# A change to a kernel

A Trainium2 kernel in Tile for eight cores. Each change is traced through the code before it is run; then its result is given, and at the end why.

## The inputs

From the reference program:

~~~python
D_MODEL = 1024
BATCH = 1
SEQ = 512
DEPTH = 2
GRID_W = 64
CTX_LEN = 256
HEAD_DIM = 64
ROPE_BASE = 10000.0
NORM_EPS = 1e-6
NEG_INF = -1e30
Q_BLOCK = 128
DIFF_HEADS = 4
DIFF_WIDTH = DIFF_HEADS * 2 * HEAD_DIM
NA_HEADS = 8
NA_WIDTH = NA_HEADS * HEAD_DIM
NA_MAX_ROWS = 8
NA_COLS = 16
AB_Q_COLS = DIFF_WIDTH + NA_WIDTH
AB_IN = 3 * DIFF_WIDTH + 3 * NA_WIDTH
AB_OUT = DIFF_WIDTH + NA_WIDTH
GQA_HEADS = 16
GQA_KV_HEADS = 4
GQA_GROUP = GQA_HEADS // GQA_KV_HEADS
SWA_WINDOW = 128
C_Q_COLS = GQA_HEADS * HEAD_DIM
C_KV_COLS = GQA_KV_HEADS * HEAD_DIM
C_IN = C_Q_COLS + 2 * C_KV_COLS
FFN_HIDDEN = (8 * D_MODEL + 3 * 256 - 1) // (3 * 256) * 256
N_EVEN = (DEPTH + 1) // 2
N_ODD = DEPTH // 2
kernel_name = "hybrid_diffattn_natten_swa_prefix_trunk"
_drawn_inputs = setup_float32
def setup_float32(seed: int = 0) -> dict:
    key = jax.random.key(0)
    ks = jax.random.split(key, 19)
    nrm = lambda k, shape, std: jax.random.normal(k, shape, jnp.float32) * std
    D = D_MODEL
    return {
        'x': nrm(ks[0], (BATCH, SEQ, D), 1.0),
        'c': nrm(ks[1], (BATCH, D), 1.0),
        'ctx': nrm(ks[2], (BATCH, CTX_LEN, D), 1.0),
        'c_ctx': nrm(ks[3], (D,), 1.0),
        'ada_w': nrm(ks[4], (DEPTH, D, 6 * D), 0.5 * D ** -0.5),
        'ada_b': nrm(ks[5], (DEPTH, 6 * D), 0.02),
        'norm_g': 1.0 + nrm(ks[6], (DEPTH, 2, D), 0.01),
        'w_in_ab': nrm(ks[7], (N_EVEN, D, AB_IN), D ** -0.5),
        'w_out_ab': nrm(ks[8], (N_EVEN, AB_OUT, D), AB_OUT ** -0.5),
        'diff_lambda': nrm(ks[9], (N_EVEN, 4, HEAD_DIM), 0.1),
        'diff_sub_g': 1.0 + nrm(ks[10], (N_EVEN, 2 * HEAD_DIM), 0.01),
        'na_rpb': nrm(ks[11], (N_EVEN, NA_HEADS, 2 * NA_MAX_ROWS - 1, 2 * NA_COLS - 1), 0.1),
        'w_in_c': nrm(ks[12], (N_ODD, D, C_IN), D ** -0.5),
        'w_out_c': nrm(ks[13], (N_ODD, C_Q_COLS, D), C_Q_COLS ** -0.5),
        'attn_sinks': nrm(ks[14], (N_ODD, GQA_HEADS), 0.5),
        'ffn_w1': nrm(ks[15], (DEPTH, D, FFN_HIDDEN), D ** -0.5),
        'ffn_w3': nrm(ks[16], (DEPTH, D, FFN_HIDDEN), D ** -0.5),
        'ffn_w2': nrm(ks[17], (DEPTH, FFN_HIDDEN, D), FFN_HIDDEN ** -0.5),
        'final_g': 1.0 + nrm(ks[18], (D,), 0.01),
    }
def setup_float32(seed=0):
    import zlib
    import numpy as np
    out = dict(_drawn_inputs(seed))
    spreads = {}
    factors = {'norm_g': 8.0,
     'diff_lambda': 8.0,
     'diff_sub_g': 21.95,
     'na_rpb': 8.0,
     'attn_sinks': 8.0,
     'final_g': 32.686}
    for name, (base, spread) in spreads.items():
        noise = np.random.default_rng([zlib.crc32(name.encode()), seed]).standard_normal(out[name].shape)
        drawn = base * np.exp(spread * noise) if base else spread * noise
        out[name] = jnp.asarray(drawn.astype(out[name].dtype))
    for name, factor in factors.items():
        out[name] = (out[name] * factor).astype(out[name].dtype)
    return out
def setup_inputs():
    return {k: jnp.asarray(v).astype(jnp.bfloat16) for k, v in setup_float32(0).items()}
~~~

## The kernel

This version passes the check below. Parts that the changes do not touch are left out, as marked.

~~~python
import math
import ml_dtypes
import numpy as np
import concourse.bass as bass
from concourse import mybir
from concourse.kernels.custom_comms.mesh import (
    tile_mesh_allgather_device,
    tile_mesh_alltoall_device,
)
AF = mybir.ActivationFunctionType
OP = mybir.AluOpType
AX = mybir.AxisListType
F32, F16, BF = mybir.dt.float32, mybir.dt.float16, mybir.dt.bfloat16
F32R = mybir.dt.float32r
CORES = ("core_a", "core_b", "hbm")
G = [list(range(8))]
EPS = 1e-6
NEG = -1e30
NX, NC_, NT = 512, 256, 768
LAM_INIT = 0.8 - 0.6 * math.exp(0.0)
HID = 352
KROWS = (128, 128, 96)
def input_shard_spec():
    return {
        "ada_w": (None, CORES, None),
        "c": (None, CORES),
        "c_ctx": (CORES,),
        "na_rpb": (None, CORES, None, None),
        "attn_sinks": (None, CORES),
        "ffn_w1": (None, None, CORES),
        "ffn_w3": (None, None, CORES),
    }
# ... lines 33 to 46 left out
def _na_mask():
    qc = np.arange(64)
    cs = np.clip(qc - 8, 0, 48)
    kc = np.arange(64)
    ok = (kc[None, :] >= cs[:, None]) & (kc[None, :] < cs[:, None] + 16)
    m = np.where(ok, 0.0, NEG).astype(np.float32)
    return np.concatenate([m, m], 0)
XR = {"x1_x": "xr0", "x2_0x": "xr1", "x3": "xr0", "x2_1x": "xr1"}
SHUF = [(i ^ 16) for i in range(32)]
def kernel(tc, ins, outs):
    nc = tc.nc
    V, S, P, T = nc.vector, nc.scalar, nc.gpsimd, nc.tensor
    dma = nc.sync.dma_start
    pid = nc.sync.partition_id()
# ... lines 61 to 74 left out
    ) as psB, tc.tile_pool(
        name="dr", bufs=1, space=bass.MemoryType.DRAM
    ) as dr, tc.manual_schedule():
        def big(name="S"):
            return psA.tile([128, 1024], F32, name=name, tag="S")
        def bank(name, shape, dt=F32):
            return psB.tile(shape, dt, name=name, tag="B")
        def run(gen):
            for _ in gen:
                pass
        def warm(n):
            ps = bank("warm", [128, 512])
            for _ in range(n):
                T.matmul(ps[:], lhsT=onesb, rhs=cbf[:, 0:512], start=True, stop=True)
        class Queue:
            def __init__(self):
                self.q = []
            def add(self, *gens):
                self.q.extend(gens)
            def step(self):
                while self.q:
                    try:
                        next(self.q[0])
                        return
                    except StopIteration:
                        self.q.pop(0)
            def drain(self):
                while self.q:
                    run(self.q.pop(0))
        bulk = []
        def after(inst, other):
            tc.add_manual_dep(
                inst.ins,
                other.ins.name,
                mybir.DependencyInfo(
                    mybir.DependencyClass.Sync, mybir.DependencyReason.DATA
                ),
                reason="paced load",
            )
        def ld(out, in_, gap=3, gate=None):
            d = dma(out=out, in_=in_)
            if gate is not None:
                after(d, gate)
            if len(bulk) >= gap:
                after(d, bulk[-gap])
            bulk.append(d)
        sdma = S.dma_start
        ccol = sb.tile([128, 2], BF, name="ccol")
        sdma(out=ccol[:, 0:1], in_=ins["c"].rearrange("a b -> b a"))
        sdma(out=ccol[:, 1:2], in_=ins["c_ctx"].rearrange("(a b) -> a b", b=1))
        cbf = sb.tile([128, 576], BF, name="cbf")
# ... lines 126 to 133 left out
        par1 = sb.tile([128, 128], BF, name="par1")
        par2 = sb.tile([9, 128], BF, name="par2")
        adaA = sb.tile([128, 2048], BF, name="adaA", tag="adaA")
        ld(adaA[:], ins["ada_w"][0, :, 0:2048])
        xtok = sb.tile([128, 6, 1024], BF, name="xtok", tag="A")
# ... lines 139 to 154 left out
        Wt = sb.tile([128, 8, 448], BF, name="Wt", tag="Wt")
        win = ins["w_in_ab"][0].rearrange("(t p) c -> p t c", p=128)
        for dst, off in ((0, 0), (64, 1024), (128, 512), (192, 2048), (384, 2560)):
# ... lines 158 to 163 left out
        rope = sb.tile([128, 1024], F32, name="rope")
        ld(rope[:], d_rope[:, :])
        cosT, sinT = rope[:, 0:512], rope[:, 512:1024]
        idh = sb.tile([128, 128], F16, name="idh")
        dma(out=idh[:], in_=d_h[:, :])
        rpb = dr.tile([64, 640], BF, name="rpb")
        zpad = sb.tile([64, 640], BF, name="zpad", tag="gsc")
# ... lines 171 to 177 left out
        lam = sb.tile([128, 256], BF, name="lam")
# ... lines 179 to 182 left out
        own = sb.tile([96, 1024], BF, name="own", tag="own")
# ... lines 184 to 186 left out
        TT = sb.tile([128, 14, 64], BF, name="TT")
# ... lines 188 to 197 left out
        adaB = sb.tile([128, 4096], BF, name="adaB", tag="adaBC")
        for i in range(2):
            ld(adaB[:, i * 2048 : i * 2048 + 2048], ins["ada_w"][0, :, 2048 + i * 2048 : 4096 + i * 2048])
        def load_wout(l, gate=None):
            w = sb.tile([128, 8, 1024], BF, name=f"wout{l}", tag="wout")
            src = ins["w_out_ab" if l == 0 else "w_out_c"][0].rearrange(
                "(t p) d -> p t d", p=128
            )
            for i in range(0, 8, 2):
                ld(w[:, i : i + 2], src[:, i : i + 2], 2, gate)
            return w
        def load_w13(l):
            w = sb.tile([128, 2, 8, HID], BF, name=f"w13_{l}", tag="w13")
            for k, nm in enumerate(("ffn_w1", "ffn_w3")):
                src = ins[nm][l].rearrange("(t p) d -> p t d", p=128)
                for i in range(0, 8, 4):
                    ld(w[:, k, i : i + 4], src[:, i : i + 4], 3)
            return w
        def load_w2(l, ts, gate=None):
            src = ins["ffn_w2"][l].rearrange("(r j) d -> j r d", r=8)
            for t in ts:
                w = sb.tile([128, 8, 1024], BF, name=f"w2_{l}_{t}", tag="ABC"[t])
                for i in range(0, 8, 2):
                    ld(
                        w[0 : KROWS[t], i : i + 2],
                        src[t * 128 : t * 128 + KROWS[t], i : i + 2],
                        2,
                        gate,
                    )
                w2[l][t] = w
        sink = sb.tile([1, 2], BF, name="sink")
# ... lines 229 to 232 left out
        eps = sb.tile([128, 1], F32, name="eps")
        V.memset(eps[:], EPS)
        th = sb.tile([128, 2], F32, name="th")
        S.activation(th[:], ccol[:], AF.Exp, scale=-1.0)
        sc = sb.tile([128, 2], F32, name="sc")
# ... lines 238 to 240 left out
        s4 = sb.tile([128, 4], F16, name="s4")
        V.tensor_copy(s4[:, 0:2], sc[:])
        V.tensor_tensor(s4[:, 2:4], sc[:], s4[:, 0:2], OP.subtract)
        def mods_send(w, nm, name):
            ps = bank("mod_ps", [128, 2, nm, 2])
            for m in range(nm):
                T.matmul(
                    ps[:, :, m, :],
                    lhsT=w[:, m * 128 : (m + 1) * 128],
                    rhs=s4[:].rearrange("p (h x) -> p h x", h=2),
                    start=True,
                    stop=True,
                )
                if m % 8 == 7:
                    yield
            part = sb.tile([128, 4 * nm], F32, name=f"modp_{name}", tag="modp")
            V.tensor_copy(part[:], ps[:].rearrange("p h m x -> p (h m x)"))
            allp = sb.tile([128, 8, 4 * nm], F32, name=f"moda_{name}", tag="moda")
            tile_mesh_allgather_device(
                tc, allp[:], part[:], "R p f -> S p R f", replica_groups=G, stream="m"
            )
            mod_parts[name] = allp
            yield
        def mods_recv(m0, nm, l, name):
            allp = mod_parts[name]
            out = sb.tile([128, nm, 2], F32, name=f"mod_{name}")
            b = PT1[:, l * 48 + m0 : l * 48 + m0 + nm]
            av = allp[:].rearrange("p r (h m x) -> p m x r h", h=2, x=2)
            for lo in range(0, nm, 16):
                sl = slice(lo, lo + 16)
                for x in range(2):
                    V.tensor_reduce(
                        out[:, sl, x], av[:, sl, x], axis=AX.XY, op=OP.add
                    )
                V.tensor_tensor(
                    out[:, sl],
                    out[:, sl],
                    b[:, sl].unsqueeze(2).to_broadcast([128, 16, 2]),
                    OP.add,
                )
                yield
            mod_out[name] = out
        mod_parts, mod_out = {}, {}
        def gscale(mod, m, l, n, name):
            g = sb.tile([128, 8, 2], F32, name=f"gs_{name}")
            V.scalar_tensor_tensor(
                g[:],
                mod[:, m : m + 8, :],
                1.0,
                PT1[:, 96 + (l * 2 + n) * 8 : 104 + (l * 2 + n) * 8]
                .unsqueeze(2)
                .to_broadcast([128, 8, 2]),
                OP.add,
                OP.mult,
            )
            return g
        I32 = mybir.dt.int32
        def rsqrt(out, ps, n, mul, tg):
            v = wk.tile([128, n], F32, name="rv", tag="rv" + tg, bufs=1)
# ... lines 300 to 306 left out
            t = wk.tile([128, n], F32, name="rn", tag="rn" + tg, bufs=1)
# ... lines 308 to 314 left out
        def rsqrt_act(out, ps, n, mul, tg):
            v = wk.tile([128, n], F32, name="rv", tag="rv" + tg, bufs=1)
            S.activation(v[:], ps, AF.Ln, scale=mul, bias=eps[:])
            S.activation(out, v[:], AF.Exp, scale=-0.5)
            yield
        xT = sb.tile([128, 8, NT], BF, name="xT", tag="C")
        junk = sb.tile([128, 1024], BF, name="junk", tag="qk")
        junk2 = sb.tile([128, 1024], BF, name="junk2", tag="m1")
        ssc = sb.tile([128, 6], F32, name="ssc")
        PT1 = sb.tile([128, 128], F32, name="PT1")
        PT2 = sb.tile([128, 9], F32, name="PT2")
        onesr_ = sb.tile([128, 128], F32, name="onesr_")
        for i, t in enumerate((4, 5, 0, 1, 2, 3)):
# ... lines 328 to 352 left out
            if i == 3:
# ... lines 354 to 356 left out
                shA = sb.tile([128, 8, 2], F16, name="shA")
                V.tensor_copy(shA[:], modA[:, 0:8, :])
        def xTk(k, lo, hi):
            return xT[:, k, lo:hi]
        Wmt = sb.tile([128, 2, 8, 448], F16, name="Wmt", tag="B")
# ... lines 362 to 365 left out
        rC = sb.tile([128, 6], F32, name="rC")
# ... lines 367 to 385 left out
        qk = sb.tile([128, NT], F32, name="qk", tag="qk")
        m1 = sb.tile([128, NT], F32, name="m1", tag="m1")
        m2 = sb.tile([128, NT], F32, name="m2")
        qb = sb.tile([128, 2, 2], F32, name="qb")
        def qk_proj(i, xc):
            lo, hi = ((0, 512), (512, 768))[xc]
            ps = bank("qkp", [128, hi - lo])
            for k in range(8):
                T.matmul(
                    ps[:],
                    lhsT=Wm[xc][:, k, i * 128 : (i + 1) * 128],
                    rhs=xTk(k, lo, hi),
                    start=k == 0,
                    stop=k == 7,
                )
            return ps, lo, hi
        def qk_evac(mm, ps, lo, hi):
            V.tensor_tensor(mm[:, lo:hi], ps[:], rB[:, lo:hi], OP.mult)
        warm(4)
        p_dx = qk_proj(0, 0)
        run(rg)
        dg = sb.tile([128, 6, 128], F32, name="dg", tag="m1")
# ... lines 408 to 424 left out
        rB = sb.tile([128, NT], F32, name="rB")
        S.copy(rB[:], ssb[:, 0:NT])
        qbp = bank("qbp", [128, 2, 2])
        for i in range(2):
            for k in range(8):
# ... lines 430 to 437 left out
        qbr = sb.tile([128, 2], F32, name="qbr")
        V.stream_shuffle(qbr[:], qb[:, 0, :], SHUF)
        qk_evac(m1, *p_dx)
        Aq = sb.tile([128, NT], F16, name="Aq", tag="Aq")
        Bk = sb.tile([128, NT], F16, name="Bk", tag="Bk")
        Ck = sb.tile([128, NT], F16, name="Ck")
        def split(lo, hi):
            S.copy(Bk[64:128, lo:hi], qk[64:128, lo:hi])
            S.copy(Aq[0:64, lo:hi], qk[0:64, lo:hi])
            V.tensor_tensor(
                Ck[64:128, lo:hi], qk[64:128, lo:hi], Bk[64:128, lo:hi], OP.subtract
            )
            V.tensor_copy(Bk[0:64, lo:hi], Bk[64:128, lo:hi])
            V.tensor_copy(Ck[0:64, lo:hi], Ck[64:128, lo:hi])
            V.tensor_tensor(
                Aq[64:128, lo:hi], qk[0:64, lo:hi], Aq[0:64, lo:hi], OP.subtract
            )
        qn = sb.tile([128, NT], F16, name="qn", tag="qn")
        kn = sb.tile([128, NT], F16, name="kn", tag="kn")
        P.memset(qn[64:128, :], 0.0)
        P.memset(kn[64:128, :], 0.0)
        osc = sb.tile([128, 8, 64], F16, name="osc")
        P.memset(osc[64:128, :, 32:64], 0.0)
        TB = TT
        P.tensor_tensor(
            TB[:], TT[:], namask.unsqueeze(1).to_broadcast([128, 14, 64]), OP.add
        )
        def na_qk(xc, lo, hi):
            for o, r0 in ((qn, 0), (kn, 64)):
                S.activation(
                    o[0:64, lo:hi],
                    m2[r0 : r0 + 64, lo:hi],
                    AF.Identity,
                    bias=qb[r0 : r0 + 64, 1, xc : xc + 1],
                )
        shf = sb.tile([128, 512], F32, name="shf", tag="xr0")
        V.stream_shuffle(shf[:], m1[:, 0:512], SHUF)
        t1 = sb.tile([128, 512], F32, name="t1", tag="xr1")
        V.scalar_tensor_tensor(t1[:], m1[:, 0:512], qb[:, 0, 0:1], cosT, OP.add, OP.mult)
        V.scalar_tensor_tensor(shf[:], shf[:], qbr[:, 0:1], sinT, OP.add, OP.mult)
        V.tensor_tensor(qk[:, 0:512], t1[:], shf[:], OP.add)
        p_dc = qk_proj(0, 1)
        vb = sb.tile([128, 2, 192], F32, name="vb")
        vbp = bank("vbp", [128, 2, 192])
        for xc in range(2):
            for k in range(8):
# ... lines 484 to 489 left out
                )
        S.copy(vb[:], vbp[:])
        Vt = sb.tile([128, 6, 192], F16, name="Vt")
        def v_proj(t):
            xc = 1 if t >= 4 else 0
            ps = bank("vps", [128, 192])
            for k in range(8):
                T.matmul(
                    ps[:],
                    lhsT=xTk(k, t * 128, (t + 1) * 128),
                    rhs=Wm[xc][:, k, 256:448],
                    start=k == 0,
                    stop=k == 7,
                )
            vt = wk.tile([128, 192], F32, name="vt", tag="vt")
            S.activation(vt[:], ps[:], AF.Copy, scale=rC[:, t : t + 1])
            P.tensor_tensor(Vt[:, t, :], vt[:], vb[:, xc, :], OP.add)
        qk_evac(m1, *p_dc)
        for t in range(3):
            v_proj(t)
        split(0, 512)
        S.activation(qk[:, 512:768], m1[:, 512:768], AF.Identity, bias=qb[:, 0, 1:2])
        split(512, 768)
        for t in range(3, 6):
            v_proj(t)
        def na_proj():
            p_nx = qk_proj(1, 0)
            yield
            qk_evac(m2, *p_nx)
            p_nc = qk_proj(1, 1)
            yield
            qk_evac(m2, *p_nc)
            na_qk(0, 0, 512)
            yield
            na_qk(1, 512, 768)
            yield
        bg = Queue()
        def attention(tiles, heat=0):
            n = len(tiles)
            st = [None] * n
            def scores(i):
                st[i] = {"s": tiles[i][0]()}
            def first(i):
                parts, s, d = tiles[i][1], st[i]["s"], st[i]
                d["nm"] = wk.tile([128, 2], F32, name="nm", tag="nm", bufs=4)
                d["l"] = wk.tile([128, 2], F32, name="l", tag="l", bufs=4)
                d["p"] = wk.tile([128, 768], F16, name="p", tag="p", bufs=3)
                if len(parts) == 1:
                    lo, hi = parts[0]
                    V.tensor_reduce(
                        d["nm"][:, 0:1], s[:, lo:hi], axis=AX.X, op=OP.max, negate=True
                    )
                else:
                    lo, hi = parts[0][0], parts[-1][1]
                    V.tensor_reduce(
                        d["nm"][:],
                        s[:, lo:hi].rearrange("p (a b) -> p a b", a=2),
                        axis=AX.X,
                        op=OP.max,
                        negate=True,
                    )
                o = 0
                for z, (lo, hi) in enumerate(parts):
                    S.activation(
                        d["p"][:, o : o + hi - lo],
                        s[:, lo:hi],
                        AF.Exp,
                        bias=d["nm"][:, z : z + 1],
                        accum_out=d["l"][:, z : z + 1],
                    )
                    o += hi - lo
            def second(i):
                parts, nkt, d = tiles[i][1], tiles[i][2], st[i]
                m = len(parts)
                r = wk.tile([128, 2], F32, name="r", tag="r", bufs=4)
                V.reciprocal(r[:, 0:m], d["l"][:, 0:m])
                w = nkt * 128 // m
                p = d["p"]
                for z in range(m):
                    sl = slice(z * w, (z + 1) * w)
                    V.tensor_scalar_mul(p[:, sl], p[:, sl], r[:, z : z + 1])
                ps = bank("pT", [128, nkt, 128], F16)
                for k in range(nkt):
                    T.transpose(ps[:, k, :], p[:, k * 128 : (k + 1) * 128], idh[:])
                d["pt"] = wk.tile([128, 6, 128], F16, name="pt", tag="pt", bufs=3)
                S.copy(d["pt"][:, 0:nkt, :], ps[:])
            scores(0)
            fin = [None] * n
            for i in range(n + 3):
                if 0 <= i - 3 < n and fin[i - 3]:
                    fin[i - 3]()
                if i + 1 < n:
                    scores(i + 1)
                if i < n:
                    first(i)
                bg.step()
                if heat and i < n:
                    warm(heat)
                if 0 <= i - 2 < n:
                    fin[i - 2] = tiles[i - 2][3](st[i - 2]["pt"])
                bg.step()
                if 0 <= i - 1 < n:
                    second(i - 1)
                bg.step()
        def a2a(src, shape, dt, name, stream, tag=None):
            dst = sb.tile(shape, dt, name=name, tag=tag or name)
            tile_mesh_alltoall_device(tc, dst[:], src[:], replica_groups=G, stream=stream)
            return dst
        def score(out, prods):
            for z, (l, r) in enumerate(prods):
                T.matmul(out, lhsT=l, rhs=r, start=z == 0, stop=z == len(prods) - 1)
        def pause(n):
            for _ in range(n):
                yield
        recv = {}
        def c_tile(j):
            q = slice(512 + j * 128, 640 + j * 128)
            def scores():
                s = big()
                score(s[:, 0:256], ((Aq[:, q], Bk[:, 512:768]), (Aq[:, q], Ck[:, 512:768])))
                score(s[:, 256:512], ((qn[:, q], kn[:, 512:768]),))
                return s
            def values(pt):
                ops = bank("ops", [128, 2, 128])
                for z, (c0, c1) in enumerate(((0, 128), (128, 192))):
                    M = c1 - c0
                    for y in range(2):
                        T.matmul(
                            ops[0:M, z, :],
                            lhsT=Vt[:, 4 + y, c0:c1],
                            rhs=pt[:, 2 * z + y, :],
                            start=y == 0,
                            stop=y == 1,
                        )
                def fin():
                    for z, M in enumerate((128, 64)):
                        V.tensor_copy(
                            osc[0:M, 4 * j : 4 * j + 4, 32 * z : 32 * z + 32],
                            ops[0:M, z, :].rearrange("p (a b) -> p a b", a=4),
                        )
                    if j == 1:
                        rc = a2a(osc, [128, 8, 64], F16, "orc", "c")
                        recv["Dc"], recv["Nc"] = rc[:, :, 0:32], rc[0:64, :, 32:64]
                return fin
            return scores, ((0, 256), (256, 512)), 4, values
        def x_tile(kind, j):
            M = 128 if kind == "D" else 64
            q = slice(j * 128, j * 128 + 128)
            def scores():
                s = big()
                for lo, hi in ((0, 512), (512, 768)):
                    if kind == "D":
                        pr = ((Aq[:, q], Bk[:, lo:hi]), (Aq[:, q], Ck[:, lo:hi]))
                    else:
                        pr = ((qn[:, q], kn[:, lo:hi]),)
                        if lo == 0:
                            pr += ((identb, TB[:, 6 - 2 * j : 14 - 2 * j, :]),)
                    score(s[:, lo:hi], pr)
                return s
            def values(pt):
                if j == 0:
                    osend[kind] = sb.tile([M, 8, 64], F16, name=f"os{kind}x", tag=f"os{kind}x")
                ops = bank("ops", [M, 128])
                for kt in range(6):
                    T.matmul(
                        ops[:],
                        lhsT=Vt[:, kt, 0:128] if kind == "D" else Vt[:, kt, 128:192],
                        rhs=pt[:, kt, :],
                        start=kt == 0,
                        stop=kt == 5,
                    )
                def fin():
                    V.tensor_copy(
                        osend[kind][:, 2 * j : 2 * j + 2, :],
                        ops[:].rearrange("p (a b) -> p a b", a=2),
                    )
                    if j == 3:
                        recv[kind + "x"] = a2a(
                            osend[kind], [M, 8, 64], F16, f"or{kind}x", "x"
                        )[:]
                        if kind == "D":
                            bg.add(pause(4), owner0_a("x"))
                return fin
            return scores, ((0, 768),), 6, values
        osend = {}
        def bc(ap, n):
            return ap.unsqueeze(2).to_broadcast([128, 8, n])
        def setup_own():
            pt2 = bank("pt2", [128, 12], BF)
            T.transpose(pt2[:, 0:9], par2[:], identb[0:9, 0:9])
            S.copy(PT2[:], pt2[:, 0:9])
            for nm, lo, n in (("x", 0, 64), ("c", 64, 32)):
                r = sb.tile([128, 8, n], F32, name=f"res_{nm}")
                ps = bank("ops", [128, 8, n], BF)
                for k in range(8):
                    T.transpose(
                        ps[:, k, :],
                        own[lo : lo + n, k * 128 : (k + 1) * 128],
                        identb[lo : lo + n, lo : lo + n],
                    )
                S.copy(r[:], ps[:])
                xres[nm] = r
                yield
            lsum = sb.tile([128, 2], F32, name="lsum")
            lprod = sb.tile([128, 2, 64], F32, name="lprod")
            lv = lam[:].rearrange("p (a b d) -> p a b d", a=2, b=2)
            V.tensor_tensor(lprod[:], lv[:, :, 0, :], lv[:, :, 1, :], OP.mult)
            V.tensor_reduce(lsum[:], lprod[:], axis=AX.X, op=OP.add)
            lexp = sb.tile([128, 2], F32, name="lexp")
            S.activation(lexp[:], lsum[:], AF.Exp)
            yield
            V.scalar_tensor_tensor(
                nlam[:], lexp[:, 1:2], -LAM_INIT, lexp[:, 0:1], OP.add, OP.subtract
            )
            V.tensor_scalar_mul(subg[:], PT2[:, 8:9], 1.0 - LAM_INIT)
            yield
        xres = {}
        nlam = sb.tile([128, 1], F32, name="nlam")
        subg = sb.tile([128, 1], F32, name="subg")
        def rms_rstd(s2, n, out):
            ps = bank("ssn", [128, n])
            for k in range(8):
                T.matmul(ps[:], lhsT=onesb, rhs=s2[:, k, :], start=k == 0, stop=k == 7)
            yield
            yield from rsqrt_act(out, ps[:], n, 1.0 / 1024, str(n))
        def gather(outs_, ins_, stream):
            with tc.collective(
# ... lines 717 to 729 left out
        def norm_mod_gather(src, s2, gs, sh, n, name, ch, res):
            r = wk.tile([128, n], F32, name="rs", tag="rs" + str(n))
            t = wk.tile([128, 8, n], F32, name="nt", tag="nt" + str(n), bufs=1)
            P.tensor_tensor(t[:], src[:], bc(gs, n), OP.mult)
            yield from rms_rstd(s2, n, r[:])
            w = 4 if ch == "x" else 8
            parts = [slice(k, k + w) for k in range(0, 8, w)]
            halls, hh = [], []
            for sl in parts:
                V.tensor_tensor(
                    t[:, sl], t[:, sl], r[:].unsqueeze(1).to_broadcast([128, w, n]), OP.mult
                )
            yield
            for z, sl in enumerate(parts):
                h = sb.tile([128, w, n], F16, name=f"h_{name}{z}", tag=f"h{ch}{z}")
                V.tensor_tensor(h[:], t[:, sl], sh[:, sl].unsqueeze(2).to_broadcast([128, w, n]), OP.add)
                hall = sb.tile(
                    [128, 8, w * n],
                    F16,
                    name=f"ha_{name}{z}",
                    tag=f"hax{z}" if ch == "x" else "Wt",
                )
                hh.append(h[:].rearrange("p k n -> p (k n)"))
                halls.append(hall)
            gather(halls, hh, ch)
            def view(k):
                a = halls[k // w][:].rearrange("p r (k n) -> p r k n", k=w)
                return a[:, :, k % w, :]
            res.append(view)
            yield
        def project_residual(steps, n, res, gate, name, out):
            o = sb.tile([128, 8, n], F32, name=name, tag=XR.get(name, name))
            s2 = wk.tile([128, 8, n], BF, name="s2", tag="s2" + str(n), bufs=1)
            out.extend((o, s2))
            pss = [bank("prj", [128, 4, n]) for _ in range(2)]
            one = len(steps) == 1
            for g, grp in enumerate(steps):
                last = g == len(steps) - 1
                for h in range(2):
                    ps = pss[h]
                    sl = slice(4 * h, 4 * h + 4)
                    for d in range(4):
                        for z, (w, mv) in enumerate(grp):
                            T.matmul(
                                ps[:, d, :],
                                lhsT=w[:, (4 * h + d) * 128 : (4 * h + d + 1) * 128],
                                rhs=mv,
                                start=g == 0 and z == 0 and (d == 0 or one),
                                stop=last and z == len(grp) - 1 and (d == 3 or one),
                            )
                        if d == 1:
                            yield
                    if not last:
                        continue
                    V.tensor_tensor(
                        o[:, sl],
                        ps[:],
                        gate[:, sl].unsqueeze(2).to_broadcast([128, 4, n]),
                        OP.mult,
                    )
                    V.tensor_tensor(o[:, sl], o[:, sl], res[:, sl], OP.add)
                    S.activation(s2[:, sl], o[:, sl], AF.Square)
                    yield
        oTs, x1s, hs = {}, {}, {"c": [], "x": []}
        def owner0_a(ch):
            n = 64 if ch == "x" else 32
            rd = recv["D" + ch]
            yield
            a = sb.tile([128, 4, n], F32, name=f"a_{ch}")
            dv = rd.rearrange("p (h s) n -> p h s n", s=2)
            V.scalar_tensor_tensor(
                a[:], dv[:, :, 1, :], nlam[:], dv[:, :, 0, :], OP.mult, OP.add
            )
            a2 = wk.tile([128, 4, n], BF, name="a2", tag="a2" + ch, bufs=1)
            V.tensor_tensor(a2[:], a[:], a[:], OP.mult)
            yield
            ps = bank("ssa", [128, 4 * n])
            T.matmul(
                ps[:],
                lhsT=onesb,
                rhs=a2[:].rearrange("p h n -> p (h n)"),
                start=True,
                stop=True,
            )
            yield
            r = wk.tile([128, 4 * n], F32, name="ra", tag="ra" + ch, bufs=1)
            yield from rsqrt_act(r[:], ps[:], 4 * n, 1.0 / 128, "a" + ch)
            oT = sb.tile([128, 8, n], F16, name=f"oT_{ch}")
            V.scalar_tensor_tensor(
                oT[:, 0:4, :],
                a[:],
                subg[:],
                r[:].rearrange("p (h n) -> p h n", h=4),
                OP.mult,
                OP.mult,
            )
            oTs[ch] = oT
            yield
        def owner0_b(ch):
            n = 64 if ch == "x" else 32
            xc = 0 if ch == "x" else 1
            oT, modB = oTs[ch], mod_out["B"]
            nv = recv["N" + ch].rearrange("p (t s) n -> p t s n", s=2)
            S.copy(oT[0:64, 4:8, :], nv[:, :, 0, :])
            V.tensor_copy(oT[64:128, 4:8, :], nv[:, :, 1, :])
            yield
            out = []
            yield from project_residual(
                [[(wout[0][:, k, :], oT[:, k, :]) for k in range(8)]],
                n,
                xres[ch],
                modB[:, 0:8, xc],
                f"x1_{ch}",
                out,
            )
            x1s[ch] = out[0]
            yield
            yield from norm_mod_gather(
                *out, gsB[0][:, :, xc], modB[:, 8:16, xc], n, f"f0{ch}", ch, hs[ch]
            )
        gsB = []
        def mods_b():
            yield from mods_recv(16, 32, 0, "B")
            gsB.append(gscale(mod_out["B"], 16, 0, 1, "B"))
            yield
        Wc = sb.tile([128, 8, 256], BF, name="Wc", tag="adaA")
        wcin = ins["w_in_c"][0].rearrange("(t p) c -> p t c", p=128)
        ld(Wc[:, :, 0:128], wcin[:, :, bass.ds(pid * 128, 128)], 3)
        for dst, off in ((128, 1024), (192, 1280)):
            ld(
                Wc[:, :, dst : dst + 64],
                wcin[:, :, bass.ds((pid // 2) * 64 + off, 64)],
                3,
            )
        ada1 = sb.tile([128, 6144], BF, name="ada1", tag="adaBC")
        for i in range(3):
            sl = slice(i * 2048, i * 2048 + 2048)
            ld(ada1[:, sl], ins["ada_w"][1, :, sl], 2)
        load_w2(0, (0, 2, 1))
        bg.add(na_proj(), mods_send(adaB, 32, "B"), setup_own(), mods_b())
        attention(
            [x_tile("D", j) for j in range(4)]
            + [x_tile("N", j) for j in range(4)]
            + [c_tile(0), c_tile(1)]
        )
        bg.drain()
        def ffn13(l, hall, ch, name, out, parts=((0, 1, 2),)):
            n = 64 if ch == "x" else 32
            gs, where = [], {}
            for i, part in enumerate(parts):
                g = sb.tile(
                    [128, 8, len(part), n],
                    BF,
                    name=f"gs_{name}{i}",
                    tag=("qk" if i == 0 else "osNx") if ch == "x" else "gsc",
                )
                gs.append(g)
                for z, t in enumerate(part):
                    where[t] = g[:, :, z, :]
            V.memset(where[2][96:128], 0.0)
            N = 8 * n
            for t in range(3):
                M = KROWS[t]
                pa = bank("fa", [128, 512])[0:M, 0:N]
                pb = big("fb")[0:M, 0:N]
                tt = wk.tile([128, 512], F32, name="tt", tag="tt", bufs=1)[0:M, 0:N]
                u = wk.tile([128, 512], F32, name="u", tag="u", bufs=1)[0:M, 0:N]
                order = [(0, 0), (0, 4), (1, 0), (1, 4)]
                if t == 0:
                    order = [(0, 0), (1, 0), (0, 4), (1, 4)]
                for w, k0 in order:
                    for k in range(k0, k0 + 4):
                        T.matmul(
                            (pa, pb)[w],
                            lhsT=w13[l][:, w, k, t * 128 : t * 128 + M],
                            rhs=hall(k),
# ... lines 906 to 908 left out
                    if (w, k0) == (0, 4):
                        S.activation(tt, pa, AF.Exp, scale=-1.0)
                        V.tensor_scalar(tt, tt, 1.0, 1e18, OP.add, OP.min)
                        S.activation(tt, tt, AF.Ln)
                        S.activation(tt, tt, AF.Exp, scale=-1.0)
# ... lines 914 to 916 left out
                V.tensor_tensor(
                    where[t][0:M],
                    u.rearrange("p (s n) -> p s n", s=8),
                    pb.rearrange("p (s n) -> p s n", s=8),
                    OP.mult,
                )
                for i, part in enumerate(parts):
                    if part[-1] == t:
                        k = len(part) * n
                        grecv = sb.tile(
                            [128, 8, k],
                            BF,
                            name=f"gr_{name}{i}",
                            tag=("m1" if i == 0 else "orNx") if ch == "x" else "grc",
                        )
                        tile_mesh_alltoall_device(
# ... lines 933 to 935 left out
                            replica_groups=G,
                            stream=ch,
                        )
                        gr = grecv[:].rearrange("p s (t n) -> p s t n", n=n)
                        out.append([(t2, gr[:, :, z, :]) for z, t2 in enumerate(part)])
                yield
        def w2_steps(l, groups):
            return [
                [
                    (w2[l][t][0 : KROWS[t], r, :], g[0 : KROWS[t], r, :])
                    for t, g in grp
                    for r in range(8)
                ]
                for grp in groups
            ]
        modB = mod_out["B"]
        grc, grx, oc, ox, h1c, h1x = [], [], [], [], [], []
        ob, ca = owner0_b("x"), owner0_a("c")
        warm(3)
        for i, _ in enumerate(ob):
            if i == 5:
                next(ca)
                next(ca)
        run(ca)
        warm(4)
        cb = owner0_b("c")
        for _ in range(5):
            next(cb)
        wout[1] = load_wout(1)
        for i, _ in enumerate(ffn13(0, hs["x"][0], "x", "0x", grx)):
            if i >= 1:
                next(cb, None)
        run(cb)
        run(mods_send(ada1, 48, "C"))
        run(ffn13(0, hs["c"][0], "c", "0c", grc))
        run(mods_recv(0, 48, 1, "C"))
        mod1 = mod_out["C"]
        gs1 = gscale(mod1, 8, 1, 0, "1")
        gs2 = gscale(mod1, 32, 1, 1, "2")
        w13[1] = load_w13(1)
        run(
            project_residual(
                w2_steps(0, grx), 64, x1s["x"], modB[:, 24:32, 0], "x2_0x", ox
            )
        )
        x2x = ox[0]
        run(norm_mod_gather(*ox, gs1[:, :, 0], mod1[:, 0:8, 0], 64, "a1x", "x", h1x))
        run(
            project_residual(
                w2_steps(0, grc), 32, x1s["c"], modB[:, 24:32, 1], "x2_0c", oc
            )
        )
        nc1 = norm_mod_gather(*oc, gs1[:, :, 1], mod1[:, 0:8, 1], 32, "a1c", "c", h1c)
        next(nc1)
        warm(4)
        run(nc1)
        h1c, h1x = h1c[0], h1x[0]
        kk = sb.tile([128, NT], F16, name="kk", tag="Aq")
        v1 = sb.tile([128, 6, 64], F16, name="v1", tag="kn")
        q1 = sb.tile([128, 512], F16, name="q1", tag="qn")
        vT = sb.tile([128, NT], F16, name="vT", tag="Bk")
        def proj(dst, hall, c0, c1, k0=0, k1=8):
            for k in range(k0, k1):
                T.matmul(
                    dst,
                    lhsT=Wc[:, k, c0:c1],
                    rhs=hall(k),
                    start=k == 0,
                    stop=k == 7,
                )
        def vtrans(t0, t1):
            ps = bank("v1p", [128, t1 - t0, 64], F16)
            for t in range(t0, t1):
                T.transpose(
                    ps[:, t - t0, :],
                    vT[64:128, t * 128 : (t + 1) * 128],
                    idh[64:128, 64:128],
                )
            S.copy(v1[:, t0:t1, :], ps[:])
        psk = bank("kx", [128, 512])
        psq = bank("qx", [128, 512])
        proj(psk[:], h1x, 128, 256, 0, 4)
        proj(psq[:], h1x, 0, 128, 0, 4)
        proj(psk[:], h1x, 128, 256, 4, 8)
        proj(psq[:], h1x, 0, 128, 4, 8)
        mk = wk.tile([128, 512], F32, name="rmk", tag="tt", bufs=1)[0:64]
        shk = wk.tile([128, 512], F32, name="rsk", tag="nt64", bufs=1)[0:64]
        mq = wk.tile([128, 512], F32, name="rmq", tag="rt64", bufs=1)
        shq = wk.tile([128, 512], F32, name="rsq", tag="u", bufs=1)
        S.copy(mk, psk[0:64, :])
        S.activation(mq[:], psq[:], AF.Copy, scale=0.125)
        S.copy(vT[64:128, 0:512], psk[64:128, :])
        V.stream_shuffle(shk, mk, SHUF)
        P.tensor_tensor(mk, mk, cosT[0:64], OP.mult)
        V.tensor_tensor(shk, shk, sinT[0:64], OP.mult)
        hv = (slice(0, 256), slice(256, 512))
        for sl in hv:
            V.stream_shuffle(shq[:, sl], mq[:, sl], SHUF)
            P.tensor_tensor(mq[:, sl], mq[:, sl], cosT[:, sl], OP.mult)
            V.tensor_tensor(shq[:, sl], shq[:, sl], sinT[:, sl], OP.mult)
        V.tensor_tensor(kk[0:64, 0:512], mk, shk, OP.add)
        for sl in hv:
            V.tensor_tensor(q1[:, sl], mq[:, sl], shq[:, sl], OP.add)
        ps = bank("kc", [128, 256])
        proj(ps[:], h1c, 128, 256)
        S.copy(kk[0:64, 512:768], ps[0:64, :])
        S.copy(kk[64:128, 512:768], ps[0:64, :])
        S.copy(vT[64:128, 512:768], ps[64:128, :])
        vtrans(0, 4)
        vtrans(4, 6)
        S.copy(kk[64:128, 0:512], kk[0:64, 0:512])
        warm(3)
        onesr = onesb[0:1, :]
        o1 = sb.tile([128, 8, 64], F16, name="o1", tag="osDx")
        def s_tile(j, a):
            ks = [k for k in (j - 1, j, j + 1) if 0 <= k < 4]
            lo = 512 - 128 * len(ks)
            nkt = len(ks) + 2
            pr = slice(64 * a, 64 * a + 64)
            def scores():
                s = big("s1")
                q = q1[pr, j * 128 : (j + 1) * 128]
                mm = T.matmul(
                    s[:, lo:512],
                    lhsT=q,
                    rhs=kk[pr, ks[0] * 128 : (ks[-1] + 1) * 128],
                    start=True,
                    stop=False,
                )
                gate1.append(mm)
                ms = [(i, mskL if k < j else mskU) for i, k in enumerate(ks) if k != j]
                for z, (i, mk) in enumerate(ms):
                    T.matmul(
                        s[:, lo + i * 128 : lo + (i + 1) * 128],
                        lhsT=identb,
                        rhs=mk,
                        start=False,
                        stop=z == len(ms) - 1,
                    )
                T.matmul(
                    s[:, 512:768], lhsT=q, rhs=kk[pr, 512:768], start=True, stop=True
                )
                T.matmul(
                    s[:, 768:769],
                    lhsT=onesr,
                    rhs=sink[0:1, a : a + 1],
                    start=True,
                    stop=True,
                )
                return s
            def values(pt):
                if a == 0:
                    ops1.append(bank("ops1", [128, 128]))
                ops = ops1[-1]
                for z, kt in enumerate(ks + [4, 5]):
                    T.matmul(
                        ops[pr, :],
                        lhsT=v1[:, kt, :],
                        rhs=pt[:, z, :],
                        start=z == 0,
                        stop=z == nkt - 1,
                    )
                if a == 1:
                    return lambda: V.tensor_copy(
                        o1[:, 2 * j : 2 * j + 2, :],
                        ops[:].rearrange("p (a b) -> p a b", a=2),
                    )
            return scores, ((lo, 769),), nkt, values
        ops1, gate1 = [], []
        def load_late():
            yield
            load_w2(1, (0, 1, 2), gate1[0])
            yield
        bg.add(load_late())
        attention([s_tile(j, a) for j in range(4) for a in range(2)], 1)
        bg.drain()
        r1 = a2a(o1, [128, 8, 64], F16, "r1", "x", "orDx")
        o3, h3, gr1, o4 = [], [], [], []
        warm(4)
        run(
            project_residual(
                [[(wout[1][:, k, :], r1[:, k, :]) for k in range(8)]],
                64,
                x2x,
                mod1[:, 16:24, 0],
                "x3",
                o3,
            )
        )
        run(norm_mod_gather(*o3, gs2[:, :, 0], mod1[:, 24:32, 0], 64, "f1x", "x", h3))
        warm(13)
        run(ffn13(1, h3[0], "x", "1x", gr1, ((0, 1), (2,))))
        run(
            project_residual(
                w2_steps(1, gr1), 64, o3[0], mod1[:, 40:48, 0], "x2_1x", o4
            )
        )
        x4, s2 = o4
        r = wk.tile([128, 64], F32, name="rs", tag="rs64")
        t = wk.tile([128, 8, 64], F32, name="nt", tag="nt64", bufs=1)
        P.tensor_tensor(t[:], x4[:], bc(PT2[:, 0:8], 64), OP.mult)
        run(rms_rstd(s2, 64, r[:]))
        y = sb.tile([128, 8, 64], BF, name="y")
        yts, yalls = [], []
        out2 = outs[0][0].rearrange("(r p) d -> p r d", p=64)
        for h in range(2):
            sl = slice(4 * h, 4 * h + 4)
            V.tensor_tensor(
                y[:, sl],
# ... lines 1145 to 1151 left out
            yt = sb.tile([64, 512], BF, name=f"yt{h}", tag=("own", "osDx")[h])
            V.tensor_copy(yt[:], yp[:].rearrange("p k d -> p (k d)"))
            yts.append(yt[:])
            yalls.append(
                sb.tile([64, 8, 512], BF, name=f"yall{h}", tag=("wout", "w13")[h])
# ... lines 1157 to 1161 left out
~~~

## The check

Each version is built for the chip and then run in the instruction-level simulator with its race detector on. The run must end, and the outputs must be finite and agree with the reference within bounds. A version can fail by a data race, a semaphore race, a deadlock, NaN or inf, wrong values, a read of memory that it has not written, or a refusal by the build. The simulator fills memory that was never written with NaN and refuses most reads of bytes that still belong to an earlier tile. Tile gives a tile its slot at its first write; tiles of one tag take their slots in the order in which the code first writes them, while other ready work may be reordered; a deadlock over slots is found when the kernel is built.

## Change 1, to the kernel above

~~~diff
--- before.py
+++ after.py
@@ -513,17 +513,16 @@
         for t in range(3, 6):
             v_proj(t)
         def na_proj():
+            p_nc = qk_proj(1, 1)
+            qk_evac(m2, *p_nc)
+            na_qk(1, 512, 768)
             p_nx = qk_proj(1, 0)
             yield
             qk_evac(m2, *p_nx)
-            p_nc = qk_proj(1, 1)
-            yield
-            qk_evac(m2, *p_nc)
+            yield
             na_qk(0, 0, 512)
             yield
-            na_qk(1, 512, 768)
-            yield
-        bg = Queue()
+        bg, bg2 = Queue(), Queue()
         def attention(tiles, heat=0):
             n = len(tiles)
             st = [None] * n
@@ -584,10 +583,11 @@
                     first(i)
                 bg.step()
                 if heat and i < n:
-                    warm(heat)
+                    warm(heat + (2 if i < 2 else 0))
                 if 0 <= i - 2 < n:
                     fin[i - 2] = tiles[i - 2][3](st[i - 2]["pt"])
                 bg.step()
+                bg2.step()
                 if 0 <= i - 1 < n:
                     second(i - 1)
                 bg.step()
@@ -630,6 +630,7 @@
                     if j == 1:
                         rc = a2a(osc, [128, 8, 64], F16, "orc", "c")
                         recv["Dc"], recv["Nc"] = rc[:, :, 0:32], rc[0:64, :, 32:64]
+                        bg.add(pause(4), owner0_c())
                 return fin
             return scores, ((0, 256), (256, 512)), 4, values
         def x_tile(kind, j):
@@ -668,7 +669,7 @@
                             osend[kind], [M, 8, 64], F16, f"or{kind}x", "x"
                         )[:]
                         if kind == "D":
-                            bg.add(pause(4), owner0_a("x"))
+                            bg2.add(pause(2), owner0_a("x"))
                 return fin
             return scores, ((0, 768),), 6, values
         osend = {}
@@ -852,27 +853,6 @@
             yield from mods_recv(16, 32, 0, "B")
             gsB.append(gscale(mod_out["B"], 16, 0, 1, "B"))
             yield
-        Wc = sb.tile([128, 8, 256], BF, name="Wc", tag="adaA")
-        wcin = ins["w_in_c"][0].rearrange("(t p) c -> p t c", p=128)
-        ld(Wc[:, :, 0:128], wcin[:, :, bass.ds(pid * 128, 128)], 3)
-        for dst, off in ((128, 1024), (192, 1280)):
-            ld(
-                Wc[:, :, dst : dst + 64],
-                wcin[:, :, bass.ds((pid // 2) * 64 + off, 64)],
-                3,
-            )
-        ada1 = sb.tile([128, 6144], BF, name="ada1", tag="adaBC")
-        for i in range(3):
-            sl = slice(i * 2048, i * 2048 + 2048)
-            ld(ada1[:, sl], ins["ada_w"][1, :, sl], 2)
-        load_w2(0, (0, 2, 1))
-        bg.add(na_proj(), mods_send(adaB, 32, "B"), setup_own(), mods_b())
-        attention(
-            [x_tile("D", j) for j in range(4)]
-            + [x_tile("N", j) for j in range(4)]
-            + [c_tile(0), c_tile(1)]
-        )
-        bg.drain()
         def ffn13(l, hall, ch, name, out, parts=((0, 1, 2),)):
             n = 64 if ch == "x" else 32
             gs, where = [], {}
@@ -891,7 +871,7 @@
             for t in range(3):
                 M = KROWS[t]
                 pa = bank("fa", [128, 512])[0:M, 0:N]
-                pb = big("fb")[0:M, 0:N]
+                pb = (big("fb") if ch == "x" else bank("fb", [128, 512]))[0:M, 0:N]
                 tt = wk.tile([128, 512], F32, name="tt", tag="tt", bufs=1)[0:M, 0:N]
                 u = wk.tile([128, 512], F32, name="u", tag="u", bufs=1)[0:M, 0:N]
                 order = [(0, 0), (0, 4), (1, 0), (1, 4)]
@@ -939,6 +919,33 @@
                         gr = grecv[:].rearrange("p s (t n) -> p s t n", n=n)
                         out.append([(t2, gr[:, :, z, :]) for z, t2 in enumerate(part)])
                 yield
+        grc, grx = [], []
+        def owner0_c():
+            yield from owner0_a("c")
+            yield from owner0_b("c")
+            yield from pause(5)
+            yield from ffn13(0, hs["c"][0], "c", "0c", grc)
+        Wc = sb.tile([128, 8, 256], BF, name="Wc", tag="adaA")
+        wcin = ins["w_in_c"][0].rearrange("(t p) c -> p t c", p=128)
+        ld(Wc[:, :, 0:128], wcin[:, :, bass.ds(pid * 128, 128)], 3)
+        for dst, off in ((128, 1024), (192, 1280)):
+            ld(
+                Wc[:, :, dst : dst + 64],
+                wcin[:, :, bass.ds((pid // 2) * 64 + off, 64)],
+                3,
+            )
+        ada1 = sb.tile([128, 6144], BF, name="ada1", tag="adaBC")
+        for i in range(3):
+            sl = slice(i * 2048, i * 2048 + 2048)
+            ld(ada1[:, sl], ins["ada_w"][1, :, sl], 2)
+        load_w2(0, (0, 2, 1))
+        bg.add(na_proj(), mods_send(adaB, 32, "B"), setup_own(), mods_b())
+        attention(
+            [x_tile("D", 0), c_tile(0), c_tile(1)]
+            + [x_tile("D", j) for j in range(1, 4)]
+            + [x_tile("N", j) for j in range(4)]
+        )
+        bg2.drain()
         def w2_steps(l, groups):
             return [
                 [
@@ -949,46 +956,41 @@
                 for grp in groups
             ]
         modB = mod_out["B"]
-        grc, grx, oc, ox, h1c, h1x = [], [], [], [], [], []
-        ob, ca = owner0_b("x"), owner0_a("c")
-        warm(3)
-        for i, _ in enumerate(ob):
-            if i == 5:
-                next(ca)
-                next(ca)
-        run(ca)
-        warm(4)
-        cb = owner0_b("c")
+        oc, ox, h1c, h1x = [], [], [], []
+        def mods_c():
+            yield from mods_send(ada1, 48, "C")
+            yield from pause(4)
+            yield from mods_recv(0, 48, 1, "C")
+        bg.add(mods_c())
         for _ in range(5):
-            next(cb)
+            bg.step()
+        for i, _ in enumerate(owner0_b("x")):
+            if i >= 5:
+                bg.step()
+                bg.step()
+        for _ in range(8):
+            bg.step()
         wout[1] = load_wout(1)
         for i, _ in enumerate(ffn13(0, hs["x"][0], "x", "0x", grx)):
-            if i >= 1:
-                next(cb, None)
-        run(cb)
-        run(mods_send(ada1, 48, "C"))
-        run(ffn13(0, hs["c"][0], "c", "0c", grc))
-        run(mods_recv(0, 48, 1, "C"))
+            bg.step()
+        bg.drain()
         mod1 = mod_out["C"]
         gs1 = gscale(mod1, 8, 1, 0, "1")
         gs2 = gscale(mod1, 32, 1, 1, "2")
         w13[1] = load_w13(1)
         run(
             project_residual(
-                w2_steps(0, grx), 64, x1s["x"], modB[:, 24:32, 0], "x2_0x", ox
+                w2_steps(0, grc), 32, x1s["c"], modB[:, 24:32, 1], "x2_0c", oc
             )
         )
+        nc1 = norm_mod_gather(*oc, gs1[:, :, 1], mod1[:, 0:8, 1], 32, "a1c", "c", h1c)
+        for _ in project_residual(
+            w2_steps(0, grx), 64, x1s["x"], modB[:, 24:32, 0], "x2_0x", ox
+        ):
+            next(nc1, None)
+        run(nc1)
         x2x = ox[0]
         run(norm_mod_gather(*ox, gs1[:, :, 0], mod1[:, 0:8, 0], 64, "a1x", "x", h1x))
-        run(
-            project_residual(
-                w2_steps(0, grc), 32, x1s["c"], modB[:, 24:32, 1], "x2_0c", oc
-            )
-        )
-        nc1 = norm_mod_gather(*oc, gs1[:, :, 1], mod1[:, 0:8, 1], 32, "a1c", "c", h1c)
-        next(nc1)
-        warm(4)
-        run(nc1)
         h1c, h1x = h1c[0], h1x[0]
         kk = sb.tile([128, NT], F16, name="kk", tag="Aq")
         v1 = sb.tile([128, 6, 64], F16, name="v1", tag="kn")
@@ -1012,6 +1014,13 @@
                     idh[64:128, 64:128],
                 )
             S.copy(v1[:, t0:t1, :], ps[:])
+        ps = bank("kc", [128, 256])
+        proj(ps[:], h1c, 128, 256)
+        S.copy(kk[0:64, 512:768], ps[0:64, :])
+        S.copy(kk[64:128, 512:768], ps[0:64, :])
+        S.copy(vT[64:128, 512:768], ps[64:128, :])
+        vtrans(4, 6)
+        warm(12)
         psk = bank("kx", [128, 512])
         psq = bank("qx", [128, 512])
         proj(psk[:], h1x, 128, 256, 0, 4)
@@ -1036,15 +1045,10 @@
         V.tensor_tensor(kk[0:64, 0:512], mk, shk, OP.add)
         for sl in hv:
             V.tensor_tensor(q1[:, sl], mq[:, sl], shq[:, sl], OP.add)
-        ps = bank("kc", [128, 256])
-        proj(ps[:], h1c, 128, 256)
-        S.copy(kk[0:64, 512:768], ps[0:64, :])
-        S.copy(kk[64:128, 512:768], ps[0:64, :])
-        S.copy(vT[64:128, 512:768], ps[64:128, :])
+        warm(2)
         vtrans(0, 4)
-        vtrans(4, 6)
         S.copy(kk[64:128, 0:512], kk[0:64, 0:512])
-        warm(3)
+        warm(4)
         onesr = onesb[0:1, :]
         o1 = sb.tile([128, 8, 64], F16, name="o1", tag="osDx")
         def s_tile(j, a):
~~~

### Trace

1. Hunks in order.
 - `na_proj`: the context half moves first (`qk_proj(1, 1)`, `qk_evac`, `na_qk(1, 512, 768)`), then the x half. Touches `m2`, `qn`, `kn`, tag "B". `bg2` is a second queue.
 - `attention`: `warm(heat + ...)` under `if heat`, and one `bg2.step()` per trip.
 - `c_tile` fin: adds `pause(4), owner0_c()` to `bg`. `x_tile` fin: `owner0_a("x")` goes to `bg2`.
 - The `Wc`, `ada1`, `load_w2`, `attention` block moves below `ffn13`. Tiles become D0, c0, c1, D1..D3, N0..N3.
 - `ffn13`: `pb` for "c" becomes `bank("fb", [128, 512])`, one bank of tag "B" instead of "S".
 - `owner0_c` chains `owner0_a`, `owner0_b`, a pause and `ffn13` for "c".
 - The tail is rescheduled: `mods_c` on `bg`, interleaved with `owner0_b("x")` and `ffn13`. The "c" residual goes ahead of the x residual, with `nc1` interleaved.
 - `kc` and `vtrans(4, 6)` precede `kx`/`qx`; `warm` counts change.

2. `na_proj`, new order. A first `next` runs `qk_proj(1, 1)`, which needs `Wm[1]` and `xTk(k, 512, 768)`. It then runs `qk_evac(m2, ...)` on columns 512:768, and `na_qk(1, 512, 768)`, which writes `qn[0:64, 512:768]` and `kn[0:64, 512:768]`. After `qk_proj(1, 0)` it yields. The bias `qb[..., 1, xc]` is filled before `qbr`. The body is internally ordered: `m2` columns are written before `na_qk` reads them. Nothing executes at `na_proj()` itself, because the body has `yield`; the first `next` must come from `bg.step()`.

3. The new tile order, run by hand; n = 10. `scores(0)` is D0: `Aq`, `Bk`, `Ck`, all filled by the two `split` calls. Loop i = 0: the `i - 3` test fails. Then `if i + 1 < n: scores(i + 1)` issues `scores(1)`. Tile 1 is now `c_tile(0)`, with `q = slice(512, 640)`. Its second score is `((qn[:, q], kn[:, 512:768]),)`, over all 128 partitions of both tiles. Only after that come `first(0)` and the first `bg.step()`.

4. Question: who has written `qn[0:64, 512:640]` and `kn[0:64, 512:768]` by then? The writers of `qn` and `kn` are `P.memset(qn[64:128, :], 0.0)`, `P.memset(kn[64:128, :], 0.0)` and `na_qk`. The memsets cover partitions 64 to 127 only. `na_qk` is called only in `na_proj`, which is added by `bg.add(na_proj(), ...)` immediately before `attention`. `bg` is stepped first inside the loop, after `scores(1)`. Its first step therefore emits the writes of columns 512:768 after the matmul that reads them.

5. Could Tile turn the order round? Dependencies follow the order in which accesses are traced. The matmul is traced first, so the later `S.activation` into `qn` is a write after a read and must wait for it. The tile already holds its slot from the memset, so the matmul has no missing slot to wait for either. It reads 64 partitions of each operand that no instruction has written. Tag "qn" is used later by `q1` and "kn" by `v1`, both well after this; no earlier printed tile holds those bytes. The rows are thus unwritten memory, which the simulator fills with NaN. In the old order `c_tile(0)` was tile 8, scored at i = 7, long after the three `na_proj` steps of i = 0. This is a finding: a read before first write, on every core.

6. Does it matter numerically? The contraction runs over all 128 partitions, so zeros in rows 64:128 do not mask the low rows. `s[:, 256:512]` would be NaN, and with it `nm`, `p` and `osc` columns 32:64.

7. `c_tile(1)` is scored at i = 1, after the three steps of i = 0, the first of which wrote columns 512:768 of both. It is sound. N0 is tile 6, scored at i = 5, after `na_qk(0, 0, 512)`; sound as well.

8. Queue timing of `owner0_c`. `c_tile(1)` is tile 2, so its fin runs at i = 5 and adds to `bg`. Ahead in `bg` are `na_proj` (3 steps), `mods_send` (4 + 1), `setup_own` (4) and `mods_b` (3), 15 in all, which is i = 0..4. `nlam`, `subg`, `xres["c"]`, `mod_out["B"]` and `gsB` exist before `owner0_a`/`owner0_b` use them. FIFO order in `bg` also guarantees this.

9. `owner0_a("x")` on `bg2`: D3 is tile 5, its fin is at i = 8. `nlam` and `subg` were emitted by i = 3 or so. `bg2` gets steps at i = 8..12, and `bg2.drain()` finishes it before `owner0_b("x")` reads `oTs["x"]`. Closed.

10. `wout[1] = load_wout(1)` reuses tag "wout". From i = 5, `bg` has 24 steps: pause 4, `owner0_a` 5, `owner0_b` 10 make 19, then the pause of 5. So `owner0_b("c")` has read `wout[0]` before attention ends, and `owner0_b("x")` runs before the reload. Closed.

11. Banks. In `owner0_b("c")` inside attention each `prj` bank is first written one step before its evacuation, with at most one attention bank between. The `fb` bank has 8 x 32 = 256 fp32 columns in use, within 2 KiB. The slot count of `psB` is in the left-out lines, so the margin is not claimed; no deadlock shows in the printed order.

12. Tail. `kk[:, 512:768]` and `vT[64:128, 512:768]` are written before `vtrans(4, 6)` reads them, and `vtrans(0, 4)` follows the `vT[64:128, 0:512]` copy. `x2_0c` uses `grc`, filled by `ffn13` before `bg.drain()` returns; `mod_out["C"]` likewise. The interleaved `nc1` reads `oc`, complete by then. The lines of `gather` and part of `ffn13` are left out.

13. Weighing. The only fault found is certain on any schedule: `scores(1)` of `c_tile(0)` reads `qn[0:64, 512:640]` and `kn[0:64, 512:768]` before `na_proj` is stepped. NaN is what those unwritten bytes carry, so the symptom may be described as NaN, but the first fault met is the read of unwritten memory. The forecast is a failure by that read.

Verdict before the run: it reads memory that it has not written, or goes out of bounds (chance of passing: 4 in 100).

### Result

The version read memory that it had not written, or went out of bounds.

~~~text
concourse.bass_interp.WorkerFailure: Worker process crashed during simulation: 1 (exit code 1), 2 (exit code 1), 3 (exit code 1), 4 (exit code 1), 5 (exit code 1), 6 (exit code 1), 7 (exit code 1), 8 (exit code 1)
Worker 1 raised RuntimeError: Attempt to read data for sbuf tensor qn_407 (id: 53) accessed memory that's partially uninitialized
(The other workers' errors are in this exception's `raised`, and on stderr.)
~~~

## Trying a fix

Step 4 of the trace already found this fault, and step 5 ruled out a reordering: "qn_407" is the tile `qn`, whose rows 0:64 `c_tile(0)` reads in `scores(1)`. The repair must trace the first step of `na_proj` before `attention`.

~~~diff
--- before.py
+++ after.py
@@ -941,4 +941,5 @@
         load_w2(0, (0, 2, 1))
         bg.add(na_proj(), mods_send(adaB, 32, "B"), setup_own(), mods_b())
+        bg.step()
         attention(
             [x_tile("D", 0), c_tile(0), c_tile(1)]
~~~

The added step traces the context half of `na_proj`, so both `qn` and `kn` hold columns 512:768 before `scores(1)`. The bank of `qk_proj(1, 0)` stays live only until the next queue step, with no other tag "B" tile written between. Later background work moves one step earlier, and `owner0_c` still starts after fourteen queued steps. The risk left is a second fault in the new interleaving that the crash hid, through left-out slot counts or collectives. Chance of passing: 83 in 100.

The patched version passed the check.

The run confirms that one queue step traced before `attention` removes the unwritten read; the patched version was not run on a chip. This cures the fault and keeps the new tile order, giving up only `scores(0)`, `scores(1)` and `first(0)` ahead of the first `na_proj` step. The forecast's "after fourteen queued steps" leaves steps out: fourteen of the first fifteen now fall in the loop and one before it, and the four steps of `pause(4)` also precede `owner0_c`. Its "later background work moves one step earlier" holds only for those first fifteen: `c_tile(1)`'s fin still adds `owner0_c` at i = 5, to a queue already empty, so its steps stay where they were. "Must trace the first step of `na_proj` before `attention`" is stricter than needed: a place ahead of `scores(1)` is enough for this read. No clash hidden in the left-out slot counts or collectives showed.

## Why change 1 failed

The order of emission decides the case, and it comes from the code: `attention` runs `scores(i + 1)` before the first `bg.step()` of a trip, so a queued producer cannot serve the second tile's scores unless it is stepped earlier. Before the change `c_tile(0)` was tile 8, which protected these lines. A chip would be harmed too: the product would use leftover bytes, and they reach `osc` columns 32:64 (not run).

The trace in hindsight. Steps 3 to 5 decided it, and the passing run of the patched version bears them out.

Step 5 is inexact in "long after the three `na_proj` steps of i = 0", said of the old order. The old `na_proj` had four yields, and `na_qk(1, 512, 768)` ran in the fourth step, at i = 1. Scoring at i = 7 was still well after it.

Step 2's claim about `qb` rested on left-out lines; step 11 declined to claim a slot margin for the same reason. Step 12 is wrong to say that `vtrans(4, 6)` reads `kk`: it reads only `vT[64:128, 512:768]`, which is written before it.

To carry over. When tiles in a software-pipelined loop are reordered and their operands are produced by a background generator, compare the trip that issues each tile's scores with the generator step that completes the writes of the partitions and columns they read, the look-ahead of `scores(i + 1)` included.
